# A change to a kernel

A Trainium2 kernel in Tile. Each change is traced through the code before it is run; then its result is given, and at the end why.

## The inputs

From the reference program:

~~~python
D_MODEL = 1024
BATCH = 1
SEQ = 256
DEPTH = 1
MEM_LEN = 256
MLA_NOPE = 128
MLA_ROPE = 64
MLA_V = 128
MLA_HEADS = D_MODEL // MLA_V
MLA_KV_RANK = 256
GLA_HEADS = 4
GLA_DK = D_MODEL // 2 // GLA_HEADS
GLA_DV = D_MODEL // GLA_HEADS
GLA_GATE_RANK = 16
GLA_GATE_NORMALIZER = 16.0
GLA_CHUNK = 64
MEM_HEADS = 4
MEM_DQK = 64
MEM_DV = D_MODEL // MEM_HEADS
N_BRANCHES = 3
D_FF = 4 * D_MODEL
ATTN_BLOCK = 128
ROPE_THETA = 10000.0
EPS = 1e-6
IN_SPLITS = (
    MLA_HEADS * (MLA_NOPE + MLA_ROPE),
    MLA_KV_RANK,
    MLA_ROPE,
    GLA_HEADS * GLA_DK,
    GLA_HEADS * GLA_DK,
    GLA_HEADS * GLA_DV,
    GLA_GATE_RANK,
    GLA_HEADS * GLA_DV,
    MEM_HEADS * MEM_DQK,
    N_BRANCHES * D_MODEL,
)
D_IN = sum(IN_SPLITS)
GRID_W = 64
CTX_LEN = 256
HEAD_DIM = 64
A_HEADS = 8
A_KV_HEADS = 2
A_GROUPS = A_HEADS // A_KV_HEADS
B_HEADS = 8
B_KV_HEADS = 2
B_GROUPS = B_HEADS // B_KV_HEADS
WINDOW = 128
BLOCK = 128
D_FF_2 = 2816
CONV_WIDTH = 3
LN_EPS = 1e-5
N_MOD = 6
def setup_inputs(seed=0):
    out = dict(first_inputs(seed))
    for name, value in second_inputs(seed + 1).items():
        if name != "x":
            out[name + "_2"] = value
    return out
def setup_inputs(seed=0):
    import zlib
    import numpy as np
    out = dict(_drawn_inputs(seed))
    spreads = {}
    factors = {'g_mix': 4.041,
     'b_gate': 8.0,
     'g_ckv': 8.0,
     'g_q_nope': 8.0,
     'g_k_nope': 8.0,
     'g_q_rope': 8.0,
     'g_k_rope': 8.0,
     'b_gla_gate': 8.0,
     'g_gla_out': 8.0,
     'g_mem': 8.0,
     'g_q_mem': 8.0,
     'g_k_mem': 8.0,
     'g_ffn': 3.334,
     'ctx_2': 8.0,
     'c_ctx_2': 6.141,
     'b_mod_2': 5.738,
     'b_in_2': 8.0,
     'attn_sink_2': 8.0,
     'q_norm_g_2': 8.0,
     'k_norm_g_2': 8.0,
     'w_branch_b_2': 2.958,
     'ln1_b_2': 2.876,
     'conv_b_2': 8.0,
     'ln2_b_2': 2.85}
    for name, (base, spread) in spreads.items():
        noise = np.random.default_rng([zlib.crc32(name.encode()), seed]).standard_normal(out[name].shape)
        drawn = base * np.exp(spread * noise) if base else spread * noise
        out[name] = jnp.asarray(drawn.astype(out[name].dtype))
    for name, factor in factors.items():
        out[name] = (out[name] * factor).astype(out[name].dtype)
    return out
~~~

## The kernel

This version passes the check below. Parts that the changes do not touch are left out, as marked.

~~~python
from contextlib import ExitStack
import numpy as np
import concourse.bass as bass
import concourse.tile as tile
from concourse import mybir
from concourse._compat import with_exitstack
F32 = mybir.dt.float32
F32R = mybir.dt.float32r
BF16 = mybir.dt.bfloat16
I32 = mybir.dt.int32
U8 = mybir.dt.uint8
AF = mybir.ActivationFunctionType
# ... lines 13 to 24 left out
HALF = 1024
# ... lines 26 to 40 left out
class Line:
    def __init__(self, gen, t):
        self.gen, self.t, self.done = gen, t, False
class Order:
    def __init__(self, nc):
        self.e = {"PE": 0.0, "A": 0.0, "V": 0.0, "G": 0.0}
        self.cur = Line(None, 0.0)
        self.lines = []
        self.raw = {"A": nc.scalar, "V": nc.vector, "G": nc.gpsimd}
    def charge(self, eng, us):
        start = max(self.e[eng], self.cur.t)
        self.e[eng] = self.cur.t = start + us
    def spawn(self, gen, t=None):
        line = Line(gen, self.e["PE"] if t is None else t)
        self.lines.append(line)
        return line
    def advance(self, line):
        prev, self.cur = self.cur, line
# ... lines 59 to 63 left out
        self.cur = prev
    def poll(self):
        while True:
            now = self.e["PE"]
            line = next((x for x in self.lines if x.t <= now), None)
            if line is None:
                return
            self.advance(line)
    def step(self):
        if not self.lines:
            return False
        line = min(self.lines, key=lambda x: x.t)
        self.e["PE"] = max(self.e["PE"], line.t)
        self.advance(line)
        return True
class Engine:
    def __init__(self, order, name):
        self.order, self.name, self.eng = order, name, order.raw[name]
    def __getattr__(self, op):
        f = getattr(self.eng, op)
        name, order = self.name, self.order
        def call(*args, **kw):
            o = kw.get("out", args[0] if args else None)
# ... lines 87 to 89 left out
            if op in ("reduce_max", "reduce_sum", "bn_stats"):
                src = kw.get("in_", args[1] if len(args) > 1 else o)
                n = 1
                for w in src.shape[1:]:
                    n *= w
            if name == "A":
                us = 0.2 + 0.00085 * n + (0.1 if kw.get("accum_out") is not None else 0)
            elif name == "V":
                us = 0.15 + 0.00106 * n
            elif kw.get("op") == ALU.pow:
# ... lines 100 to 108 left out
@with_exitstack
def kernel_body(ctx: ExitStack, tc: tile.TileContext, d, out):
    nc = tc.nc
    SY = nc.sync
    od = Order(nc)
    V, A, G = Engine(od, "V"), Engine(od, "A"), Engine(od, "G")
    const = ctx.enter_context(tc.tile_pool(name="const", bufs=1))
    wp = ctx.enter_context(tc.tile_pool(name="wp", bufs=3))
    big = ctx.enter_context(tc.tile_pool(name="big", bufs=8))
    midp = ctx.enter_context(tc.tile_pool(name="midp", bufs=8))
    t5p = ctx.enter_context(tc.tile_pool(name="t5p", bufs=15))
    tmp = ctx.enter_context(tc.tile_pool(name="tmp", bufs=24))
    psp = ctx.enter_context(tc.tile_pool(name="psp", bufs=1, space=PSUM))
    uid = [0]
    def nm(s):
        uid[0] += 1
        return f"{s}_{uid[0]}"
    banks = [psp.tile([128, 512], F32, tag=f"ps{i}", name=f"ps{i}") for i in range(8)]
    bank_free = {i: 0.0 for i in range(8)}
    bank_of = {}
    def bank():
        if not bank_free:
            return None
        i = min(bank_free, key=bank_free.get)
        t = bank_free.pop(i)
        od.cur.t = max(od.cur.t, t)
        bank_of[id(banks[i])] = i
        return banks[i]
    def free(*bs):
        for b in bs:
            bank_free[bank_of.pop(id(b))] = od.cur.t
    def n_free():
        return sum(t <= od.e["PE"] + 0.2 for t in bank_free.values())
    def until(cond):
        while not cond():
            od.cur.t = max(od.cur.t, od.e["PE"]) + 0.2
            yield
    def sm(w, name="s"):
        if w > 32:
            return t5p.tile([128, 512], F32, tag="C", name=nm(name))[:, :w]
        return tmp.tile([128, 32], F32, tag="s", name=nm(name))[:, :w]
    def t5(dt=F32, name="t5"):
        return t5p.tile([128, 512], dt, tag="C", name=nm(name))
    def mid(dt=F32, name="mid"):
        return midp.tile([128, 1024], dt, tag="B", name=nm(name))
    def bigt(dt=F32, name="big"):
        return big.tile([128, 2048], dt, tag="A", name=nm(name))
    def two(t):
        return t.rearrange("p (t v) -> p t v", t=2)
    def k_t(t):
        return t.rearrange("p (k t) -> p k t", t=T)
    def act3():
        return k_t(bigt(F32R, "ah")), k_t(bigt(F32R, "al"))
    def tok(t):
        return slice(t * 128, (t + 1) * 128)
    def mm(o, lhsT, rhs, start, stop):
        nc.tensor.matmul(o, lhsT=lhsT, rhs=rhs, start=start, stop=stop)
        n = 1
        for w in rhs.shape[1:]:
            n *= w
        if rhs.dtype == F32R:
            us = 0.00042 * n
        elif rhs.dtype == BF16:
            us = 0.00045 * n
        else:
            us = max(0.11, 0.00168 * n) * {32: 0.27, 64: 0.53}.get(lhsT.shape[-1], 1.0)
        od.charge("PE", us)
    def mm3(o, lh, ll, rh, rl, start, stop):
        mm(o, lh, rh, start, False)
        mm(o, lh, rl, False, False)
        mm(o, ll, rh, False, stop)
    def tp(o, src):
        nc.tensor.transpose(o, src, ident)
        od.charge("PE", 0.109)
    chunks = []
    st = {}
    def sub_engine(t):
        if st.get("calm") or max(od.e["V"], t) + 1.2 <= max(od.e["G"], t) + 2.7:
            return V
        return G
# ... lines 189 to 194 stand in the diff
                src, n = chunks[c][:2]
                raw = wp.tile([128, 2 * HALF], F32, tag="raw", name=nm("raw"))
                SY.dma_start(out=raw[:, :2 * n], in_=src)
# ... lines 198 to 215 stand in the diff
                    V.tensor_copy(h[:, :n], src)
                sub_engine(od.cur.t).tensor_tensor(
                    out=l[:, :n], in0=src, in1=h[:, :n].bitcast(F32), op=ALU.subtract)
                self.split[self.n_split] = (h[:, :n], l[:, :n], od.cur.t)
                od.cur = prev
                if i == 1:
                    self.raws.pop(c)
# ... lines 223 to 236 stand in the diff
    ws = Stream()
    lines = {}
    def track(key, line):
        lines.setdefault(key, []).append(line)
    def u_fm(x, post, key=None, nk=KT, quantum=2):
        while n_free() < 1:
            yield "wait"
        xh, xl = st[x]
        ps = bank()
        for c in range(2):
            h, l = ws.next()
            wh, wl = (a.rearrange("p (k c) -> p k c", k=nk) for a in (h, l))
            o = ps[:, c * 256:(c + 1) * 256]
            for k in range(nk):
                mm3(o, wh[:, k, :], wl[:, k, :], xh[:, k, :], xl[:, k, :], k == 0, k == nk - 1)
                if k % quantum == quantum - 1:
                    yield
        track(key, od.spawn(post(ps)))
    def u_tm(nh, n, x, post, key=None, nk=KT):
        while n_free() < 2:
            yield "wait"
        xh, xl = st[x]
        ps = [bank(), bank()]
        per = nk // nh
        for i in range(nh):
            h, l = ws.next()
            wh, wl = (a.rearrange("p (k c) -> p k c", k=per) for a in (h, l))
            for t in range(2):
                for k in range(per):
                    kk = i * per + k
                    o = ps[t][:, :n]
                    mm(o, xh[:, kk, tok(t)], wh[:, k, :], kk == 0, False)
                    mm(o, xh[:, kk, tok(t)], wl[:, k, :], False, False)
                    mm(o, xl[:, kk, tok(t)], wh[:, k, :], False, kk == nk - 1)
                    yield
                if i == nh - 1:
                    track(key, od.spawn(post(ps[t], t)))
    def u_out(ks, nk, xs):
        if ks[0] == 0:
            while n_free() < 4:
                yield "wait"
            st["po"] = [bank() for _ in range(4)]
        ps = st["po"]
        for k in ks:
            h, l = ws.next()
            xh, xl = xs(k)
            for t in range(2):
                for c in range(2):
                    o = ps[t * 2 + c]
                    cc = slice(c * 512, (c + 1) * 512)
                    mm(o, xh[:, tok(t)], h[:, cc], k == 0, False)
                    mm(o, xh[:, tok(t)], l[:, cc], False, False)
                    mm(o, xl[:, tok(t)], h[:, cc], False, k == nk - 1)
                    yield
    def u_out_last(ks, nk, xs, post, key):
        ps = st["po"]
        hs = ws.take(len(ks))
        for t in range(2):
            for i, k in enumerate(ks):
                h, l, ready_t = hs[i]
                xh, xl = xs(k)
                od.cur.t = max(od.cur.t, ready_t)
                for c in range(2):
                    o = ps[t * 2 + c]
                    cc = slice(c * 512, (c + 1) * 512)
                    mm(o, xh[:, tok(t)], h[:, cc], k == 0, False)
                    mm(o, xh[:, tok(t)], l[:, cc], False, False)
# ... lines 304 to 310 stand in the diff
            yield "wait"
        xh, xl = st[x]
        ps = [bank(), bank()]
        hs = ws.take(3)
        per = KT // 4
        for t, first in ((0, True), (1, True), (0, False), (1, False)):
            while not (x, t) in st:
                yield "wait"
            if t == 0 and not first:
                hs = [ws.next() + (0.0,)]
            for i, (h, l, ready_t) in enumerate(hs):
                od.cur.t = max(od.cur.t, ready_t)
                wh, wl = (a.rearrange("p (k c) -> p k c", k=per) for a in (h, l))
                for k in range(per):
                    kk = (i if first else 3) * per + k
                    o = ps[t][:, :n]
                    mm(o, xh[:, kk, tok(t)], wh[:, k, :], kk == 0, False)
                    mm(o, xh[:, kk, tok(t)], wl[:, k, :], False, False)
# ... lines 329 to 335 stand in the diff
        while not all(x.done for x in lines):
            yield "wait"
    def run(main):
        line = Line(main, 0.0)
        while True:
            od.cur = line
            line.t = 0.0
            try:
                r = next(line.gen)
            except StopIteration:
# ... lines 346 to 351 stand in the diff
        while od.step():
            pass
    vec = const.tile([128, NVEC], F32, name="vec")
    row = const.tile([128, NROW], F32, name="row")
    cst = const.tile([128, NCST], F32, name="cst")
    lmask = const.tile([128, 8, 128], U8, name="lmask")
    def vc(name, i=0, n=1):
        a = VEC[name][0] + i
        return vec[:, a:a + n]
    def rw(name):
        return row[:, ROW[name][0]:ROW[name][1]]
    def cs(name):
        return cst[:, CST[name][0]:CST[name][1]]
    ident = cs("ident")
    neghalf = const.tile([128, 16], F32, name="neghalf")
    one = const.tile([128, 1], F32, name="one")
    identb = const.tile([128, 128], BF16, name="identb")
    maskb = const.tile([128, 3, 128], BF16, name="maskb")
    def rstd_of(ss, n, eps, scale):
        v = sm(n, "rv")
        G.tensor_scalar(out=v, in0=ss, scalar1=scale, scalar2=eps, op0=ALU.mult, op1=ALU.add)
        r = sm(n, "rr")
        G.tensor_tensor(out=r, in0=v, in1=neghalf[:, :n], op=ALU.pow)
        return r
    def split_act(src, hi, lo):
        A.copy(hi, src)
        V.tensor_tensor(out=lo, in0=src, in1=hi.bitcast(F32), op=ALU.subtract)
    def bc(ap, n):
        return ap.unsqueeze(2).to_broadcast([128, ap.shape[1], n])
    def heads(ap, w=64):
        return ap.rearrange("p (n w) -> p n w", w=w)
    def rms_rows(src, g_row, dst):
        ss = sm(1, "ss")
        A.activation(out=dst, in_=src, func=AF.Square, accum_out=ss)
        yield
        r = rstd_of(ss, 1, EPS, 1.0 / D)
        yield
        V.scalar_tensor_tensor(out=dst, in0=src, scalar=r, in1=g_row, op0=ALU.mult, op1=ALU.mult)
        yield
    def tm_to_fm(s, t, xh, xl, scale=None, bias=None, nk=KT):
        for k0 in range(0, nk, 4):
            m = min(4, nk - k0)
            yield from until(lambda: n_free() >= 1)
            ps = bank()
            for k in range(m):
                tp(ps[:, k * 128:(k + 1) * 128], s[:, (k0 + k) * 128:(k0 + k + 1) * 128])
            yield
            pv = ps[:, :m * 128].rearrange("p (k t) -> p k t", k=m)
            hi, lo = xh[:, k0:k0 + m, tok(t)], xl[:, k0:k0 + m, tok(t)]
            if scale is None:
                split_act(pv, hi, lo)
            else:
                fv = t5(name="tf")[:, :m * 128].rearrange("p (k t) -> p k t", k=m)
                for k in range(m):
                    A.activation(out=hi[:, k, :], in_=pv[:, k, :], func=AF.Identity, scale=scale(k0 + k),
                                 bias=bias(k0 + k) if bias else 0.0)
                    V.tensor_scalar(out=fv[:, k, :], in0=pv[:, k, :], scalar1=scale(k0 + k),
                                    scalar2=bias(k0 + k) if bias else 0.0, op0=ALU.mult, op1=ALU.add)
                V.tensor_tensor(out=lo, in0=fv, in1=hi.bitcast(F32), op=ALU.subtract)
            free(ps)
            yield
    def rope(src, n, ctab, stab, half, dst):
        w = n * 64
        a, b = sm(w if w > 32 else 64, "ra"), sm(w if w > 32 else 64, "rb")
        E2 = G if n > 2 else V
        V.tensor_tensor(out=heads(a), in0=heads(src), in1=ctab.unsqueeze(1).to_broadcast([128, n, 64]), op=ALU.mult)
        E2.tensor_tensor(out=heads(b), in0=heads(src), in1=stab.unsqueeze(1).to_broadcast([128, n, 64]), op=ALU.mult)
        yield
        def v(x):
            return x.rearrange("p (m two f) -> p m two f", two=2, f=half)
        av, bv, ov = v(a), v(b), v(dst)
        V.tensor_tensor(out=ov[:, :, 0, :], in0=av[:, :, 0, :], in1=bv[:, :, 1, :], op=ALU.subtract)
        V.tensor_tensor(out=ov[:, :, 1, :], in0=av[:, :, 1, :], in1=bv[:, :, 0, :], op=ALU.add)
        yield
    def head_rms(src, n, w, dst):
        sq = sm(n * w, "sq")
        A.activation(out=sq, in_=src, func=AF.Square)
        yield
        ss = sm(n, "hs")
        V.reduce_sum(ss, heads(sq, w), axis=AX.X)
# ... lines 432 to 434 left out
        V.tensor_tensor(out=heads(dst, w), in0=heads(src, w), in1=bc(r, w), op=ALU.mult)
    def to_T(src, dst, t, scale=None):
        n = src.shape[1] // 128
        yield from until(lambda: n_free() >= 1)
        pt = bank()
        for i in range(n):
            tp(pt[:, i * 128:(i + 1) * 128], src[:, i * 128:(i + 1) * 128])
        yield
        pv = pt[:, :n * 128].rearrange("p (i t) -> p i t", i=n)
        if scale is None:
# ... lines 445 to 458 left out
    def prologue():
# ... lines 460 to 467 left out
        G.memset(neghalf, -0.5)
        G.memset(one, 1.0)
# ... lines 470 to 476 left out
    def rope_tables():
# ... lines 478 to 486 left out
            V.tensor_scalar(out=ang[:, t, :], in0=cs("inv"), scalar1=pos[:, t:t + 1], scalar2=None, op0=ALU.mult)
        kk_ = const.tile([128, 2, 32], F32, name="kk_")
        V.tensor_scalar(out=kk_, in0=ang, scalar1=float(1.0 / (2 * np.pi)), scalar2=None, op0=ALU.mult)
        V.tensor_scalar(out=kk_, in0=kk_, scalar1=12582912.0, scalar2=None, op0=ALU.add)
        V.tensor_scalar(out=kk_, in0=kk_, scalar1=-12582912.0, scalar2=None, op0=ALU.add)
        for cc in (C1, C2, C3):
            V.scalar_tensor_tensor(out=ang, in0=kk_, scalar=-cc, in1=ang, op0=ALU.mult, op1=ALU.add)
        V.tensor_scalar(out=ang, in0=ang, scalar1=3.141592, scalar2=-3.141592, op0=ALU.min, op1=ALU.max)
        yield
        sin1 = const.tile([128, 2, 32], F32, name="sin1")
        cos1 = const.tile([128, 2, 32], F32, name="cos1")
        A.activation(out=sin1, in_=ang, func=AF.Sin)
        A.activation(out=cos1, in_=ang, func=AF.Sin, scale=0.5)
        yield
        V.tensor_tensor(out=cos1, in0=cos1, in1=cos1, op=ALU.mult)
        V.tensor_scalar(out=cos1, in0=cos1, scalar1=-2.0, scalar2=1.0, op0=ALU.mult, op1=ALU.add)
        for which, tb in (("c", cos1), ("s", sin1)):
            for q, g in (("q", "gq_rope"), ("k", "gk_rope")):
                o = const.tile([128, 2, 64], F32, name=f"tab_{q}_{which}")
                for hf in range(2):
                    V.tensor_tensor(out=o[:, :, hf * 32:(hf + 1) * 32], in0=tb,
                                    in1=rw(g)[:, hf * 32:(hf + 1) * 32].unsqueeze(1).to_broadcast([128, 2, 32]),
                                    op=ALU.mult)
                tabs[q, which] = o
        ax = cs("ax").rearrange("p (w t f) -> p w t f", w=2, t=2)
        for i, which in enumerate(("c", "s")):
            tabs["a", which] = ax[:, i]
            for q, g in (("q2", "qn2"), ("k2", "kn2")):
                o = const.tile([128, 2, 64], F32, name=f"tab_{q}_{which}")
                V.tensor_tensor(out=o, in0=ax[:, i], in1=rw(g).unsqueeze(1).to_broadcast([128, 2, 64]), op=ALU.mult)
                tabs[q, which] = o
        bgh = const.tile([128, 24], F32, name="bgh")
        V.tensor_scalar(out=bgh, in0=vc("b_gate", 0, 24), scalar1=0.5, scalar2=None, op0=ALU.mult)
        bg2 = const.tile([128, 16], F32, name="bg2")
        V.tensor_scalar(out=bg2, in0=vc("b_g2", 0, 16), scalar1=0.5, scalar2=None, op0=ALU.mult)
        ggh = const.tile([128, 2], F32, name="ggh")
        V.tensor_scalar(out=ggh, in0=vc("g_gla", 0, 2), scalar1=0.5, scalar2=None, op0=ALU.mult)
        st["bgh"], st["bg2"], st["ggh"] = bgh, bg2, ggh
        cT = const.tile([128, 8, 2], F32, name="cT")
        G.memset(ones, 1.0)
        for i, name in enumerate(("c", "cc")):
            th = sm(8, "cth")
            A.activation(out=th, in_=vc(name, 0, 8), func=AF.Tanh, scale=0.5)
            V.scalar_tensor_tensor(out=th, in0=th, scalar=1.0, in1=vc(name, 0, 8), op0=ALU.add, op1=ALU.mult)
            V.tensor_scalar(out=cT[:, :, i], in0=th, scalar1=0.5, scalar2=None, op0=ALU.mult)
        st["cv"] = cT
    mod = const.tile([128, 48, 2], F32, name="mod")
    ones = const.tile([128, 128], F32, name="ones")
    def mod_worker():
        steps = [(m, k) for m in MOD_ORDER for k in range(8)]
        raws, at = {}, {}
        def load(i):
            if i < len(steps):
                m, k = steps[i]
                raws[i] = wp.tile([128, 1024], F32, tag="rawm", name=nm("rawm"), bufs=2)
                at[i] = max(od.cur.t, od.e["A"]) + 4.0
                nc.scalar.dma_start(out=raws[i], in_=d["w_mod"][m, k])
        load(0)
        od.cur.t += 4.0
        yield
        for i, (m, k) in enumerate(steps):
            load(i + 1)
            yield from until(lambda: od.cur.t >= at[i])
            yield from until(lambda: od.e["V"] <= od.e["PE"] + (0.2 if m not in st["urgent"] else 2.0))
            if k == 0:
                if m == 2:
                    yield from until(lambda: "ffn1" in st)
                back = i // 8 - (1 if m < 2 or MOD_ORDER[i // 8 - 1] < 2 else 2)
                if back >= 0:
                    yield from until(lambda: ready(("mod", MOD_ORDER[back])))
                accs = [wp.tile([128, 1024], F32, tag="macc", name=nm("macc"), bufs=2) for _ in range(2 if m < 2 else 1)]
            src = raws.pop(i)
            for v, acc in enumerate(accs):
                c = st["cv"][:, k, v:v + 1]
                if k == 0:
                    V.tensor_scalar(out=acc, in0=src, scalar1=c, scalar2=None, op0=ALU.mult)
                else:
                    V.scalar_tensor_tensor(out=acc, in0=src, scalar=c, in1=acc, op0=ALU.mult, op1=ALU.add)
            od.cur.t = max(od.cur.t, od.e["PE"]) + 1.0
            yield
# ... lines 567 to 573 stand in the diff
                st["gate_r"] = two(bigt(name="gate_r"))
            gb = mid(name="gb")
            nc.gpsimd.dma_start(out=gb, in_=d["b_mod_rows"][m // 3])
            for g in range(2):
                yield from until(lambda: n_free() >= 1)
                cc = slice(g * 512, (g + 1) * 512)
                pg = bank()
                mm(pg, ones, accs[0][:, cc], True, True)
                yield
                V.tensor_tensor(out=st["gate_r"][:, m // 3, cc], in0=pg, in1=gb[:, cc], op=ALU.add)
                free(pg)
            return
        yield from until(lambda: n_free() >= 1)
        ps = bank()
        n = 0
        for acc in accs:
            for g in range(2):
                mm(ps[32 * n:32 * n + 32, :], ones[:, 0:32], acc[:, g * 512:(g + 1) * 512], True, True)
                n += 1
        yield
        rows = t5(name="mrow")
        A.copy(rows[:32 * n], ps[:32 * n])
        free(ps)
        yield
        yield from until(lambda: n_free() >= 1)
        pt = bank()
        for i in range(4):
            nc.tensor.transpose(pt[:, i * 128:i * 128 + 32 * n], rows[:32 * n, i * 128:(i + 1) * 128], ident[:32 * n, :32 * n])
            od.charge("PE", 0.109)
        yield
        for v in range(len(accs)):
            for g in range(2):
                f = m * 8 + g * 4
                src = pt.rearrange("p (i q r) -> p i q r", i=4, q=4)[:, :, 2 * v + g, 0]
                V.tensor_tensor(out=mod[:, f:f + 4, v], in0=src, in1=vc("b_mod", f, 4), op=ALU.add)
        free(pt)
        if m in (1, 4):
            V.tensor_scalar(out=mod[:, m * 8:m * 8 + 8, :len(accs)], in0=mod[:, m * 8:m * 8 + 8, :len(accs)],
                            scalar1=1.0, scalar2=None, op0=ALU.add)
        if m == 4:
            sc2 = const.tile([128, 8], F32, name="sc2")
            V.tensor_tensor(out=sc2, in0=vc("ln1_g", 0, 8), in1=mod[:, 32:40, 0], op=ALU.mult)
            sh2 = const.tile([128, 8], F32, name="sh2")
            V.tensor_tensor(out=sh2, in0=vc("ln1_b", 0, 8), in1=mod[:, 32:40, 0], op=ALU.mult)
            V.tensor_tensor(out=sh2, in0=sh2, in1=mod[:, 24:32, 0], op=ALU.add)
            st["sc2"], st["sh2"] = sc2, sh2
    def p_odd(ps, t):
        if t == 0:
            st["kz"] = k_t(t5(name="kz"))
            G.memset(st["kz"], 0.0)
            st["ck"] = (k_t(t5(F32R, "ckh")), k_t(t5(F32R, "ckl")))
            st["aT"] = t5(name="aT")[:, :T]
            G.memset(st["aT"], 0.0)
        od_ = sm(336, "odd")
        A.copy(od_, ps[:, :336])
        free(ps)
        ss = sm(2, "oss")
        junk = sm(256, "oj")
        A.activation(out=junk, in_=od_[:, 0:256], func=AF.Square, accum_out=ss[:, 0:1])
        A.activation(out=junk[:, :64], in_=od_[:, 256:320], func=AF.Square, scale=2.0, accum_out=ss[:, 1:2])
        yield
        r = rstd_of(ss, 2, EPS, 1.0 / 256)
        yield
        cn = sm(256, "cn")
        V.tensor_scalar(out=cn, in0=od_[:, 0:256], scalar1=r[:, 0:1], scalar2=None, op0=ALU.mult)
        V.tensor_scalar(out=od_[:, 256:320], in0=od_[:, 256:320], scalar1=r[:, 1:2], scalar2=None, op0=ALU.mult)
        yield
        yield from tm_to_fm(cn, t, st["ck"][0], st["ck"][1], scale=lambda k: vc("g_ckv", k), nk=2)
        kd = sm(192, "kd")
        yield from rope(od_[:, 256:320], 1, tabs["k", "c"][:, t, :], tabs["k", "s"][:, t, :], 32, kd[:, 0:64])
        V.tensor_copy(kd[:, 64:128], kd[:, 0:64])
        V.memset(kd[:, 128:160], 1.0)
        V.tensor_copy(kd[:, 128:144], od_[:, 320:336])
        yield
        yield from until(lambda: n_free() >= 1)
        pt = bank()
        tp(pt[:, 0:128], kd[:, 0:128])
        tp(pt[0:32, 128:256], kd[:, 128:160])
        yield
        A.copy(st["kz"][0:64, 0, tok(t)], pt[0:64, 0:128])
# ... lines 654 to 695 left out
    def p_sr(g):
        def post(ps, t):
            th = t5(name="th")
            A.activation(out=th, in_=ps, func=AF.Tanh, scale=0.5)
            yield
            V.scalar_tensor_tensor(out=st["sr"][:, t, g * 512:(g + 1) * 512], in0=th, scalar=1.0, in1=ps,
# ... lines 702 to 710 left out
    def softmax(views, groups, scale, outs):
# ... lines 712 to 717 left out
        V.tensor_scalar(out=nmx, in0=mx, scalar1=-scale, scalar2=None, op0=ALU.mult)
# ... lines 719 to 728 left out
        for p, g in zip(outs, groups):
            for i in range(g):
                G.tensor_scalar(out=p[:, i, :], in0=p[:, i, :], scalar1=rc[:, o:o + 1], scalar2=1.0,
# ... lines 732 to 834 left out
    def c_gla(h):
# ... lines 836 to 853 left out
        for l0 in (0, 4):
            ll = slice(l0, l0 + 4)
            G.tensor_tensor(out=xk[:, ll, :], in0=eE[:, ll, :], in1=kg[:, h, :].unsqueeze(1).to_broadcast([128, 4, T]), op=ALU.mult)
            V.tensor_tensor(out=xq[:, ll, :], in0=eE[:, ll, :], in1=qg[:, h, :].unsqueeze(1).to_broadcast([128, 4, T]), op=ALU.mult)
        AT = sm(384, "AT")
        G.memset(AT[:, 0:256], 0.0)
# ... lines 860 to 935 left out
        V.tensor_tensor(out=y, in0=y, in1=o, op=ALU.add)
        yield
        u = st.pop(("g1", j))
        V.scalar_tensor_tensor(out=u, in0=u, scalar=1.0, in1=pt, op0=ALU.add, op1=ALU.mult)
# ... lines 940 to 947 left out
        A.activation(out=yh[:, jj, :], in_=yv, func=AF.Copy, scale=0.5)
        yield
        V.scalar_tensor_tensor(out=yl[:, jj, :], in0=yv, scalar=0.5, in1=yh[:, jj, :].bitcast(F32),
                               op0=ALU.mult, op1=ALU.subtract)
# ... lines 952 to 1000 left out
    def put_k(src, kst, jt):
        dup = sm(256, "dup")
        dv = dup.rearrange("p (c e f) -> p c e f", c=2, e=2)
        for e in range(2):
            V.tensor_copy(dv[:, :, e, :], heads(src))
# ... lines 1006 to 1044 left out
    def p_q2(br):
        def post(ps, t):
# ... lines 1047 to 1058 left out
            for h0 in (0, 4):
                qd = t5(name="qd")
                qv = qd.rearrange("p (h e f) -> p h e f", h=4, e=2)
                for e in range(2):
                    G.tensor_copy(qv[:, :, e, :], heads(qr[:, h0 * 64:h0 * 64 + 256]))
# ... lines 1064 to 1075 left out
    def c_head(br, t, c, g, pT):
# ... lines 1077 to 1087 left out
        V.reduce_max(mx, s, axis=AX.X)
# ... lines 1089 to 1096 left out
        A.activation(out=p, in_=s, func=AF.Exp, scale=0.125, bias=nmx, accum_out=sums)
# ... lines 1098 to 1105 left out
        G.tensor_scalar(out=p, in0=p, scalar1=rc, scalar2=1.0, op0=ALU.mult, op1=ALU.mult)
# ... lines 1107 to 1119 left out
    def attn2(order, worker, n_workers):
        for i, (br, t, c, g) in enumerate(order):
# ... lines 1122 to 1124 left out
            yield from until(lambda: st.get(("go", br)))
# ... lines 1126 to 1186 left out
        V.bn_aggr(out=mv, in_=stt)
# ... lines 1188 to 1190 left out
    def c_x3(t, po):
        xr, mean, r = yield from layer_stats(po, t, st["x2"])
        yield
        st["calm"] = t == 0
# ... lines 1195 to 1202 left out
        yield from until(lambda: not st["calm"])
        G.tensor_tensor(out=x3[:, t, :], in0=xn, in1=st["lnr"][0], op=ALU.mult)
        G.tensor_tensor(out=x3[:, t, :], in0=x3[:, t, :], in1=st["lnr"][1], op=ALU.add)
# ... lines 1206 to 1245 left out
    def add(unit, *srcs, key=None, n=0):
        expect[key] = expect.get(key, 0) + n
        plan.append(unit)
        chunks.extend(srcs)
# ... lines 1250 to 1255 left out
    def wait_for(*keys):
        def g():
            while not ready(*keys):
                yield "wait"
        plan.append(g)
    def ready(*keys):
        return all(len(lines.get(key, ())) >= max(1, expect.get(key, 0)) and all(x.done for x in lines[key]) for key in keys)
    def wait_until(cond):
        def g():
            while not cond():
                yield "wait"
        plan.append(g)
    def add_tm(src, i, x, post, key, mods=0):
        add(lambda: u_tm(4, 512, x, post, key), (src[2 * i], HALF), (src[2 * i + 1], HALF), key=key, n=2)
    def add_fm(src, x, post, key):
        add(lambda: u_fm(x, post, key), (src, HALF), key=key, n=1)
    add(lambda: u_tm(4, 336, "h", p_odd, "odd"), (d["w_odd"][0], 672), (d["w_odd"][1], 672), key="odd", n=2)
    def start_mem():
# ... lines 1274 to 1284 left out
        for t in range(2):
            track("mem", od.spawn(chain(t), od.e["PE"] + 4.0))
        st["kzm"] = k_t(mid(name="kzm"))
        G.memset(st["kzm"], 0.0)
# ... lines 1289 to 1296 left out
    add(lambda: u_tm(2, 256, "h", p_norm_T(lambda: st["qmT"], 64, vc("g_q_mem"), "qm"), "qm"), (d["w_qm"], HALF), key="qm", n=2)
    wait_for("mem")
    add(lambda: u_tm(2, 256, "mem", p_km, "km"), (d["w_km"], HALF), key="km", n=2)
# ... lines 1300 to 1319 left out
    for g in range(4):
# ... lines 1321 to 1324 left out
        add(lambda post=post: u_tm(1, 512, "ck", post, "kv", nk=2), *([(d["w_ukv"][g // 2], HALF)] if g % 2 == 0 else []),
# ... lines 1326 to 1378 left out
    for i in range(4):
# ... lines 1380 to 1383 left out
        srcs = [(d["w_o"][i], HALF)]
# ... lines 1385 to 1407 left out
    for i in range(16):
        add_fm(d["w_up"][i], "h2", p_up(i), ("up", i))
        if i > 0:
            wait_for(("up", i - 1))
            add(lambda i=i: u_out([2 * i - 2, 2 * i - 1][:31 - 2 * i], 32, lambda k: tuple(a[:, k % 2, :] for a in st["f", k // 2])),
                (d["w_down"][i - 1], HALF))
# ... lines 1414 to 1418 left out
    add(lambda: u_out_last([29, 30, 31], 32, lambda k: tuple(a[:, k % 2, :] for a in st["f", k // 2]), c_x2, "x2"),
        (d["w_down"][15], HALF), key="x2", n=2)
    add(lambda: u_tm_first(512, "u", p_kv(False), "kv2"), (d["w_in_2_tm"][0], HALF), (d["w_in_2_tm"][1], HALF), key="kv2", n=2)
# ... lines 1422 to 1457 left out
    for i in range(4):
        wait_for(("br", i))
        srcs = [(d["w_out_2"][i], HALF, lambda: st["gate_r"][:, 0, :])]
        if i < 3:
            add(lambda i=i: u_out([2 * i, 2 * i + 1][:5 - 2 * i], 8, xs_m), *srcs)
        else:
            call(start_v)
            call(lambda: st.update(calm=True))
# ... lines 1466 to 1485 left out
    add(lambda: u_tm_first(512, "v", p_up2_tm, "up2_tm"), (d["w_up_2_tm"][0], HALF), (d["w_up_2_tm"][1], HALF))
    for i in range(2, N_FF2):
        add_fm(d["w_up_2"][i - 2], "v", p_up2(i), ("up2", i))
        if i > 0 and i % 2 == (i == N_FF2 - 1) and i != N_FF2 - 2:
            j = i // 2 - 1
            wait_for(("up2", 2 * j + 1))
            add(lambda i=i, j=j: u_out([2 * j, 2 * j + 1][:N_FF2 - i], N_FF2, xs_f2), (d["w_down_2"][j], HALF, gate5))
    wait_for(("up2", N_FF2 - 1))
    call(lambda: st.update(calm=True))
    add(lambda: u_out_last([N_FF2 - 3, N_FF2 - 2, N_FF2 - 1], N_FF2, xs_f2, c_out, "out"), (d["w_down_2"][N_FF2 // 2 - 1], HALF, gate5))
    pro = prologue()
    load_small()
    ws.dma(3)
    def first_splits():
        ws.ahead(2)
# ... lines 1501 to 1528 left out
def _constants():
# ... lines 1530 to 1548 left out
    tl = []
    for l, s in enumerate(LEVELS[:7]):
        lm[:, l, :] = (a // (2 * s) == b // (2 * s)) & (a % (2 * s) < s) & (b % (2 * s) >= s)
        mid = b // (2 * s) * (2 * s) + s
        tl.append(np.where(b >= mid, (a >= mid) & (a <= b), (a > b) & (a < mid)))
    lm[:, 7, :] = np.eye(128)
    t7 = [a > b, a <= b]
    tm = np.concatenate(tl[:4] + tl[4:] + [t7[0]] + tl[4:] + [t7[1]], axis=1).astype(np.float32)
    return c, lm, np.ascontiguousarray(tm)
def _layout(i):
# ... lines 1559 to 1565 left out
    for name, src in (("g_ckv", "g_ckv"),
# ... lines 1567 to 1569 left out
        pv(name, _col(i[src][0]))
# ... lines 1571 to 1652 left out
~~~

## The check

Each version is built for the chip and then run in the instruction-level simulator with its race detector on. The run must end, and the outputs must be finite and agree with the reference within bounds. A version can fail by a data race, a semaphore race, a deadlock, NaN or inf, wrong values, a read of memory that it has not written, or a refusal by the build. The simulator fills memory that was never written with NaN and refuses most reads of bytes that still belong to an earlier tile. Tile gives a tile its slot at its first write; tiles of one tag take their slots in the order in which the code first writes them, while other ready work may be reordered; a deadlock over slots is found when the kernel is built.

## Change 1, to the kernel above

~~~diff
--- before.py
+++ after.py
@@ -189,6 +189,8 @@
     class Stream:
         def __init__(self):
             self.raws, self.n_dma, self.n_split, self.n_next, self.split, self.t_dma = {}, 0, 0, 0, {}, 3.0
+            self.n_fold = self.base = 0
+            self.wide = None
         def dma(self, upto):
             while self.n_dma < min(upto, len(chunks)):
                 c = self.n_dma
@@ -198,18 +200,35 @@
                 self.t_dma = max(self.t_dma, od.e["PE"]) + 2.8 * n / HALF
                 self.raws[c] = (raw, self.t_dma)
                 self.n_dma += 1
+        def fold(self, upto):
+            while self.n_fold < upto:
+                c, i = divmod(self.n_fold, 2)
+                if len(chunks[c]) > 2:
+                    src = self.raws[c][0][:, i * HALF:(i + 1) * HALF]
+                    sub_engine(od.cur.t).tensor_tensor(out=src, in0=src, in1=chunks[c][2](), op=ALU.mult)
+                self.n_fold += 1
+        def idle(self):
+            now = od.e["PE"]
+            prev, od.cur = od.cur, Line(None, now)
+            c = self.n_fold // 2
+            if c in self.raws and self.raws[c][1] <= now and od.e["G"] <= now and not st.get("calm"):
+                self.fold(self.n_fold + 1)
+            c = self.n_split // 2
+            if (self.wide is not None and self.base >= self.wide and self.n_split < self.base + 5 and c in self.raws and self.raws[c][1] <= now
+                    and od.e["V"] <= now and od.e["A"] <= now):
+                self.ahead(self.n_split + 1)
+            od.cur = prev
         def ahead(self, upto):
             while self.n_split < min(upto, 2 * len(chunks)):
                 c, i = divmod(self.n_split, 2)
                 n = chunks[c][1]
                 raw, t = self.raws[c]
                 src = raw[:, i * n:(i + 1) * n]
-                th, tl, bufs = ("rawm", "macc", 2) if st.get("spare") and self.n_split % 5 > 2 else ("wh", "wl", 3)
+                th, tl, bufs = ("rawm", "macc", 2) if self.wide is not None and (self.n_split - self.wide) % 5 > 2 else ("wh", "wl", 3)
                 h = wp.tile([128, HALF], F32R, tag=th, name=nm("wh"), bufs=bufs)
                 l = wp.tile([128, HALF], F32R, tag=tl, name=nm("wl"), bufs=bufs)
                 prev, od.cur = od.cur, Line(None, t)
-                if len(chunks[c]) > 2:
-                    sub_engine(t).tensor_tensor(out=src, in0=src, in1=chunks[c][2](), op=ALU.mult)
+                self.fold(self.n_split + 1)
                 if od.e["A"] <= od.e["V"] + 0.8:
                     A.copy(h[:, :n], src)
                 else:
@@ -223,14 +242,17 @@
                 self.n_split += 1
                 self.dma((self.n_split // 2) + 3)
         def next(self):
-            i = self.n_next
+            i = self.base = self.n_next
             self.n_next += 1
-            self.ahead(i + (5 if st.get("spare") else 3))
+            self.ahead(i + 3)
             h, l, t = self.split.pop(i)
             od.cur.t = max(od.cur.t, t)
             return h, l
+        def release(self):
+            self.base += 1
+            self.ahead(self.base + 3)
         def take(self, n):
-            i = self.n_next
+            i = self.base = self.n_next
             self.ahead(i + n)
             self.n_next += n
             return [self.split.pop(i + k) for k in range(n)]
@@ -304,7 +326,7 @@
                     mm(o, xl[:, tok(t)], h[:, cc], False, k == nk - 1)
                     yield
                 if t == 1:
-                    ws.ahead(ws.n_next + i + 1)
+                    ws.release()
             track(key, od.spawn(post(t, ps)))
     def u_tm_first(n, x, post, key):
         while n_free() < 2:
@@ -329,7 +351,7 @@
                     mm(o, xl[:, kk, tok(t)], wh[:, k, :], False, kk == KT - 1)
                     yield
                 if t == 1 and first:
-                    ws.ahead(ws.n_next + i + 1)
+                    ws.release()
             if not first:
                 track(key, od.spawn(post(ps[t], t)))
     def need(*lines):
@@ -346,6 +368,7 @@
                 break
             od.cur = Line(None, 0.0)
             od.poll()
+            ws.idle()
             if r == "wait":
                 if not od.step():
                     raise RuntimeError("nothing to wait for")
@@ -567,7 +590,7 @@
             if k == 7:
                 track(("mod", m), od.spawn(mod_post(m, accs), max(od.cur.t, od.e["V"]) + MODP))
         yield from until(lambda: ready(*(("mod", m) for m in range(6))))
-        st["spare"] = True
+        ws.wide = ws.n_split
     def mod_post(m, accs):
         if m in (2, 5):
             if "gate_r" not in st:
~~~

### Trace

1. Hunks in order.
 - `Stream.__init__` gains `n_fold`, `base` (both 0) and `wide` (None).
 - `fold(upto)` holds the gate multiply, done in place on tag `raw`.
 - `idle()` folds one half or splits one half when the modelled engines are free.
 - `ahead` selects tags `rawm`/`macc` by `(self.n_split - self.wide) % 5 > 2`, and calls `fold`.
 - `next` sets `base` and looks ahead 3 only. `release` moves `base` by one. `take` sets `base`.
 - `u_out_last` and `u_tm_first` call `ws.release()`.
 - `run` calls `ws.idle()` after `od.poll()`.
 - `mod_worker` sets `ws.wide = ws.n_split` instead of `st["spare"]`.
 - No PSUM bank or hand-written semaphore is touched.

2. Fold counter. `ahead` at split s calls `fold(s+1)`, so after each split `n_fold >= n_split`. First trip: s=0, c=0, i=0; `raws[0]` exists because `ws.dma(3)` ran before `ws.ahead(2)`. Could `fold` look up a popped raw? `raws.pop(c)` happens at i==1, after `fold(2c+2)`; the next fold index is at least 2c+2, which belongs to chunk c+1. Could a half be multiplied twice? `n_fold` rises once per half and the multiply happens only in that loop. When `idle` has already folded s, `fold(s+1)` does nothing. Closed by `while self.n_fold < upto`.

3. Shapes. `src` in `fold` uses `HALF`=1024 offsets, while `ahead` uses `n`. Chunks with a third entry are `w_out_2` and `w_down_2`, both listed with HALF, so i=1 gives columns 1024:2048 of a [128, 2048] fp32 tile. The gate `st["gate_r"][:, 0, :]` is [128, 1024]. All operands are fp32 in SBUF, legal for either `V` or `G`. The 336-column chunks (`n`=672) have two entries and only advance the counter.

4. Raw slots. `dma((n_split // 2) + 3)` after split 2c+1 reaches chunk c+3, which takes the slot of chunk c under 3 buffers. By then the fold, copy and subtract of both halves of c have been traced. An idle fold can touch only c..c+2, the live raws, and the guard `c in self.raws` keeps it there. The multiply on `G` may come well before the copy on `A`; Tile records write-then-read between them as it did for the inline version.

5. Is the gate written before an earlier fold reads it? This is the real move: `chunks[c][2]()` is now evaluated up to the raw lookahead, about 3 chunks ahead of the split, and `idle` does not test for `gate_r`. The gate half 0 is written by `mod_post(2)`, which starts after `"ffn1" in st`.
 - An FFN pair costs 48 × 0.108 ≈ 5.2 us in `u_fm` plus 24 × 0.215 ≈ 5.2 us in `u_out`, about 166 us for 16 pairs. The second block's kv2, query and attention work follows before `w_out_2`.
 - A mod row is 8 steps with a 4 us load estimate and 1 us pacing, a few tens of us.
 - The earliest idle fold of `w_out_2[0]` needs its raw loaded, so at most three chunks before its split position. That leaves wide margin if `ffn1` is set near the FFN's start; the line setting it and `MOD_ORDER` are left out.
 - `gate5` is left out too. Its first chunk follows the `w_up_2_tm` chunks and the "v" stage, which come after `w_out_2` in the plan.
 No printed line shows a read before its write; this stays the residual risk.

6. Tag rotation at the switch. Before `wide`=W every split used `wh`/`wl`, three slots. Splits W, W+1, W+2 take the slots of W-3, W-2, W-1.
 - Through `next(i)` the highest split is i+2. Split W comes with i>=W-2, so W-3 has been consumed. W+1 needs i>=W-1, W+2 needs i>=W: both old tiles have had their last matmul traced.
 - Through `idle`, `self.base >= self.wide` is required, so everything before W is consumed.
 - W+3 and W+4 take `rawm`/`macc`. `wide` is set only after `ready(*(("mod", m) for m in range(6)))`, so the last reads of every `macc` by `mod_post` are traced, and every `rawm` was popped and used in `mod_worker`.

7. Rotation in steady state. Any five successive splits hold three positions 0..2 and two positions 3..4; W+5 takes the slot of W, W+6 that of W+1, W+8 the `rawm` slot of W+3. A split s therefore needs s-5 finished in trace order. `idle` allows `n_split < base + 5`, that is s-5 < base, and `base` is the oldest half still in use. Example: base=W+2, splits W+5 and W+6 reuse W and W+1, both consumed; W+7 is refused until base=W+3. The tag choice is by difference to W, so it does not depend on W mod 5.

8. Is `base` ever too high? In `u_fm`, `u_tm` and `u_out` all matmuls of one half are traced before the following `ws.next()`. For `take(3)` at i0, base=i0 during all of t=0, so idle reaches i0+4 at most. At t==1, `release` comes after both `c` passes: base=i0+1, `ahead(i0+4)`; the old call was `n_next + i + 1` = i0+4, the same. Last trip: base=i0+3, `ahead(i0+6)`, also the same. In `u_tm_first`, `release` sits under `t == 1 and first`, after both token tiles used that half. Then `next()` returns i0+3 with base=i0+3, held through both later passes. With three `wh` slots before W, `ahead(base+3)` splits at most base+2, reusing base-1. No slot cycle.

9. Re-entry. Could `idle` or the `wide` assignment land inside `ahead`? `poll` runs only from the run loop, and `ahead` never yields. `idle` saves and restores `od.cur`. The queue order it adds on `A`, `V`, `G` consists of operations whose raw DMA, issued from `SY`, is traced earlier, so their waits on that DMA point backwards. Subtract and copy read the folded `src` later in trace order.

10. `take` when more than three are already split: `ahead(i+n)` does nothing and `split.pop(i + k)` finds all three keys. `next` with `ahead(i+3)` always leaves key i present. No remaining reader of `st["spare"]` is printed.

11. Weighing. The riskiest new access is the idle fold reading `gate_r` early; it rests on mod 2 and mod 5 having been traced long before, which the step counts support. The riskiest slot reuse is the idle split, closed by `self.base >= self.wide and self.n_split < self.base + 5`. The arithmetic stays elementwise fp32 with the same values. The forecast is that the version passes.

Verdict before the run: it passes the check (chance of passing: 88 in 100).

### Result

The version passed the check.

## Why change 1 passed

A near version deadlocked:

~~~text
DeadlockException: Deadlock detected!
Tile raw_831_5226 (needed by I-5227, InstDMACopy from kernel.py::198) is waiting for a slot of tag 'raw' of pool 'wp' (bufs=3); all of that tag's slots are held by raw_809_5101, raw_814_5126, raw_826_5204.
Tile wh_829_5222 (needed by I-5224, InstTensorCopy from kernel.py::105) is waiting for a slot of tag 'rawm' of pool 'wp' (bufs=2); all of that tag's slots are held by wh_810_5109, wh_827_5212.
If the tiles on a line above must be live at the same time, raise bufs= for their tag or give some of them another tag.
  line 1667, in kernel: with tile.TileContext(nc) as tc:
~~~

From that version to this one (the hunks that bear on the fault; 4 others are left out):

~~~diff
--- before.py
+++ after.py
@@ -190,5 +190,6 @@
         def __init__(self):
             self.raws, self.n_dma, self.n_split, self.n_next, self.split, self.t_dma = {}, 0, 0, 0, {}, 3.0
-            self.n_fold = 0
+            self.n_fold = self.base = 0
+            self.wide = None
         def dma(self, upto):
             while self.n_dma < min(upto, len(chunks)):
@@ -214,5 +215,5 @@
                 self.fold(self.n_fold + 1)
             c = self.n_split // 2
-            if (st.get("spare") and self.n_split < self.n_next + 5 and c in self.raws and self.raws[c][1] <= now
+            if (self.wide is not None and self.base >= self.wide and self.n_split < self.base + 5 and c in self.raws and self.raws[c][1] <= now
                     and od.e["V"] <= now and od.e["A"] <= now):
                 self.ahead(self.n_split + 1)
@@ -242,5 +243,5 @@
                 self.dma((self.n_split // 2) + 3)
         def next(self):
-            i = self.n_next
+            i = self.base = self.n_next
             self.n_next += 1
             self.ahead(i + 3)
@@ -248,6 +249,9 @@
             od.cur.t = max(od.cur.t, t)
             return h, l
+        def release(self):
+            self.base += 1
+            self.ahead(self.base + 3)
         def take(self, n):
-            i = self.n_next
+            i = self.base = self.n_next
             self.ahead(i + n)
             self.n_next += n
~~~

The easiest place to break is an idle split, which writes `h` and `l` before later matmuls of older halves are traced. The code's rotation is five deep: three `wh`/`wl` slots and two `rawm`/`macc` slots, so split s takes the slot of s-5. `idle` now requires `self.n_split < self.base + 5`, so s-5 is below `base`, the oldest half still being read. `next` sets `base` to i, `take` sets it to i0, and `release` raises it only after both token tiles used a half.

The near version tested `self.n_split < self.n_next + 5`. After `next` returns half i, `n_next` is i+1, so idle could split i+5 while matmuls on i were untraced; after `take(3)` it could reach i0+7. The message fits this: `wh_829_5222` needs a `rawm` slot held by `wh_810_5109` and `wh_827_5212`. Its TensorCopy then cannot read the second half of its raw tile, likely `raw_809_5101`, so `raw_831_5226` waits too. Likely the untraced reader belongs to `wh_810_5109`; whether `next` or `take` served it is not shown. As the message puts it, the build stopped over slots of Tile's tags; no chip rule decides the case.

The trace in hindsight. The forecast was right. Steps 7 and 8 decided it: s-5 < base, with `base` held through `take(3)` until each `release`. Recounted: `ahead(i0+4)` and `ahead(i0+6)` equal the old calls, and an FFN pair is 48 matmuls of 256 columns plus 24 of 512, about 5.2 us each. Step 5 rested on left-out lines (where `ffn1` is set, `MOD_ORDER`, `gate5`) and on a timing estimate; the pass settles for this build and input that no early fold met an unwritten gate. It also settles the slot-cycle doubt of steps 6 to 8.

To carry over. When idle work may prepare rotating buffers ahead of use, measure its limit from the oldest buffer whose reads are not yet all traced, not from the next one to hand out; check this separately for a consumer that takes several at once.
